# A change to a kernel

A Trainium2 kernel in raw Bass. Each change is traced through the code before it is run; then its result is given, and at the end why.

## The inputs

From the reference program:

~~~python
D_MODEL = 1024
BATCH = 1
SEQ = 1024
DEPTH = 1
HEAD_DIM = 64
FOX_HEADS = 8
FOX_WIDTH = FOX_HEADS * HEAD_DIM
MLSTM_HEADS = 8
MLSTM_QK_DIM = 32
MLSTM_V_DIM = 64
MLSTM_QK_WIDTH = MLSTM_HEADS * MLSTM_QK_DIM
MLSTM_V_WIDTH = MLSTM_HEADS * MLSTM_V_DIM
MIX_WIDTH = FOX_WIDTH + MLSTM_V_WIDTH
CONV_WIDTH = 4
FOX_BLOCK = 128
MLSTM_CHUNK = 64
SPLIT_WIDTHS = (FOX_WIDTH, FOX_WIDTH, FOX_WIDTH, FOX_HEADS,
                MLSTM_QK_WIDTH, MLSTM_QK_WIDTH, MLSTM_V_WIDTH,
                MLSTM_HEADS, MLSTM_HEADS, MLSTM_V_WIDTH)
IN_PROJ_WIDTH = sum(SPLIT_WIDTHS)
N_EXPERTS = 32
TOP_K = 4
D_EXPERT = D_MODEL
SWIGLU_ALPHA = 1.702
SWIGLU_LIMIT = 7.0
MOE_BLOCK = 128
NORM_EPS = 1e-5
kernel_name = "hymba_fox_mlstm_moe_layer"
_drawn_inputs = setup_inputs
def setup_inputs(seed: int = 0) -> dict:
    key = jax.random.key(seed)
    ks = jax.random.split(key, 20)
    n = jax.random.normal
    L = DEPTH
    return {
        "x": n(ks[0], (BATCH, SEQ, D_MODEL), jnp.float32),
        "attn_norm_w": 1.0 + 0.02 * n(ks[1], (L, D_MODEL), jnp.float32),
        "w_in": n(ks[2], (L, D_MODEL, IN_PROJ_WIDTH), jnp.float32) * D_MODEL ** -0.5,
        "fox_f_bias": 3.0 + 0.5 * n(ks[3], (L, FOX_HEADS), jnp.float32),
        "fox_q_norm_w": 1.0 + 0.02 * n(ks[4], (L, HEAD_DIM), jnp.float32),
        "fox_k_norm_w": 1.0 + 0.02 * n(ks[5], (L, HEAD_DIM), jnp.float32),
        "fox_out_norm_w": 1.0 + 0.02 * n(ks[6], (L, FOX_WIDTH), jnp.float32),
        "mlstm_conv_w": 0.5 * n(ks[7], (L, CONV_WIDTH, 2 * MLSTM_QK_WIDTH), jnp.float32),
        "mlstm_i_bias": 0.1 * n(ks[8], (L, MLSTM_HEADS), jnp.float32),
        "mlstm_f_bias": 3.0 + 0.5 * n(ks[9], (L, MLSTM_HEADS), jnp.float32),
        "mlstm_out_norm_w": 1.0 + 0.02 * n(ks[10], (L, MLSTM_V_WIDTH), jnp.float32),
        "w_out": n(ks[11], (L, MIX_WIDTH, D_MODEL), jnp.float32) * MIX_WIDTH ** -0.5,
        "moe_norm_w": 1.0 + 0.02 * n(ks[12], (L, D_MODEL), jnp.float32),
        "router_w": n(ks[13], (L, D_MODEL, N_EXPERTS), jnp.float32) * D_MODEL ** -0.5,
        "router_b": 0.01 * n(ks[14], (L, N_EXPERTS), jnp.float32),
        "expert_w_gate_up": n(ks[15], (L, N_EXPERTS, D_MODEL, 2 * D_EXPERT), jnp.float32) * D_MODEL ** -0.5,
        "expert_b_gate_up": 0.01 * n(ks[16], (L, N_EXPERTS, 2 * D_EXPERT), jnp.float32),
        "expert_w_down": n(ks[17], (L, N_EXPERTS, D_EXPERT, D_MODEL), jnp.float32) * D_EXPERT ** -0.5,
        "expert_b_down": 0.01 * n(ks[18], (L, N_EXPERTS, D_MODEL), jnp.float32),
    }
def setup_inputs(seed=0):
    import zlib
    import numpy as np
    out = dict(_drawn_inputs(seed))
    spreads = {}
    factors = {'mlstm_i_bias': 8.0, 'expert_b_gate_up': 8.0, 'expert_b_down': 8.0}
    for name, (base, spread) in spreads.items():
        noise = np.random.default_rng([zlib.crc32(name.encode()), seed]).standard_normal(out[name].shape)
        drawn = base * np.exp(spread * noise) if base else spread * noise
        out[name] = __import__('jax').numpy.asarray(drawn.astype(out[name].dtype))
    for name, factor in factors.items():
        out[name] = (out[name] * factor).astype(out[name].dtype)
    return out
~~~

## The kernel

This version passes the check below. Parts that the changes do not touch are left out, as marked.

~~~python
import math
import concourse.bass as bass
from concourse import mybir
P = 128
D = 1024
S = 1024
TT = S // P
KT = D // P
H = 8
HD = 64
QK = 32
AUG = HD + 2
SC = 2 * HD
VA = HD + 1
NE = 32
TOPK = 4
CH = 512
# ... lines 18 to 28 left out
GU = 4
HC = CH // 2
C_FQ, C_FK, C_FV, C_FF, C_MQ, C_MV, C_MI, C_MF, C_MO = 0, 512, 1024, 1536, 1544, 2056, 2568, 2576, 2584
def layer_kernel(nc, A, out):
# ... lines 33 to 36 left out
    KB = 1024
    A_X = base
    A_W = A_X + 64 * KB
    A_RAW = A_W + 64 * KB
    A_E = A_RAW + 48 * KB
    class Region:
        def __init__(self, at, size):
            self.at, self.end = at, at + size
        def take(self, name, shape, dt=f32):
            n = 4
            for d in shape[1:]:
                n *= d
            t = nc.alloc_sbuf_tensor_at(name, shape, dt, offset=self.at)
            self.at += (n + 63) // 64 * 64
            assert self.at <= self.end, name
            return t
    rx = Region(A_X, 64 * KB)
    XH = rx.take("XH", [P, KT, S], f32r)
# ... lines 55 to 62 stand in the diff
    RAW = Region(A_RAW, 48 * KB).take("RAW", [P, 3, KT, CH])
    left = nc.sbuf_usable_end - A_E
    ext = Region(A_E, left)
    ident = ext.take("ident", [P, P])
    A_CONST = ext.at
    ones = ext.take("ones", [P, P])
    before = ext.take("before", [P, P])
    causal = ext.take("causal", [P, P])
# ... lines 71 to 84 left out
    MY = Region(A_RAW, 16 * KB).take("MY", [P, TT, CH])
# ... lines 86 to 99 left out
    r1c = Region(A_RAW + 32 * KB, 16 * KB)
    wb1 = r1c.take("wb1", [P, D])
    GH = r1c.take("GH", [P, KT, P], f32r)
# ... lines 103 to 108 stand in the diff
    kw = r2d.take("kw", [P, 2 * P])
    ysq = num.rearrange("p h c -> p (h c)")[:, 0:CH]
    cneg = Region(A_RAW, 4 * KB).take("cneg", [P, S], f32r)
# ... lines 112 to 131 left out
    ps = [bank_pairs[i // 2][:, (i % 2) * CH:(i % 2 + 1) * CH] for i in range(8)]
# ... lines 133 to 135 left out
        return nc.dram_tensor(name, shape, dt, kind="Internal").ap()
    dQ, dK, dC = dram("dQ", [S, 2 * CH]), dram("dK", [S, 2 * CH]), dram("dC", [2, H, S])
    dV, dMV, dMO = dram("dV", [S, CH]), dram("dMV", [S, CH]), dram("dMO", [S, CH])
# ... lines 139 to 148 left out
    def sem(name):
        held.append(nc.alloc_semaphore(name))
        return held[-1]
# ... lines 152 to 156 left out
    def tok(t):
        return slice(t * P, (t + 1) * P)
    def bc(ap, shape):
        return ap.broadcast_to(shape)
# ... lines 161 to 166 left out
        def link(ins):
            n[0] += 1
            ins.then_inc(s, 1)
            eng.wait_ge(s, n[0])
# ... lines 171 to 174 left out
    def transposes_of(pe, t, src, s_free, s_done):
        if t >= 2:
            pe.wait_ge(s_free, t - 1)
# ... lines 178 to 182 left out
    def hi_of(act, t, s_done, s_hi, to):
        act.wait_ge(s_done, t + 1)
        for g in range(2):
            ins = act.activation(to[:, 4 * g:4 * g + 4, tok(t)], ps[2 * (t % 2) + g][:].rearrange("p (k c) -> p k c", k=4), ACT.Copy)
        ins.then_inc(s_hi, 1)
    def lo_of(dve, t, s_hi, s_done, hi, lo):
        dve.wait_ge(s_hi, t + 1)
        for g in range(2):
            ins = dve.tensor_tensor(lo[:, 4 * g:4 * g + 4, tok(t)], ps[2 * (t % 2) + g][:].rearrange("p (k c) -> p k c", k=4),
                                    hi[:, 4 * g:4 * g + 4, tok(t)].bitcast(f32), ALU.subtract)
        ins.then_inc(s_done, 1)
    KINDS = ("mv", "qk", "mo", "q", "k", "v")
# ... lines 195 to 208 stand in the diff
    def slot(h):
        p = h - STEP0
        return (p // SLOTS_A_STEP, p % SLOTS_A_STEP) if p >= 0 else (None, p)
    AFTER = range(2 * NL, STEP0 + (TT + 1) * SLOTS_A_STEP)
    def stage12():
        s_x = [sem(f"s1_x{t}") for t in range(TT)]
        s_c, s_zero, s_gw, s_qkw = sem("s1_const"), sem("s1_zero"), sem("s1_gatew"), sem("s1_qkw")
        s_wb = sem("s1_wb")
        s_ss, s_rstd, s_xn, s_tp, s_hi, s_hT = (sem("s1_" + n) for n in ("ss", "rstd", "xn", "tp", "hi", "hT"))
        s_ghi, s_g = sem("s1_ghi"), sem("s1_g")
        s_raw = [sem(f"s1_raw{q}") for q in range(4)]
        s_whi, s_w, s_wused = sem("s1_whi"), sem("s1_w"), sem("s1_wused")
        s_out = sem("s1_out")
        s_free = {"dve": sem("s1_freed_dve"), "act": sem("s1_freed_act")}
# ... lines 223 to 228 stand in the diff
        s_u, s_cw, s_v, s_ow, s_mo = s2("u"), s2("convw"), [s2("v0"), s2("v1")], s2("outw"), [s2("mo0"), s2("mo1")]
        s_qzero, s_qz, s_uz, s_sel, s_init = s2("qzero"), s2("qz"), s2("uz"), s2("sel"), s2("init")
        s_cv, s_sg, s_qk, s_kt, s_ktok = s2("conv"), s2("sig"), s2("qkt"), s2("kt"), s2("ktok")
# ... lines 232 to 236 left out
        def staged_wait(eng, i):
            if i >= SR:
                if STAGED[i - SR] in NORMED:
                    eng.wait_ge(s_lq, NORMED[STAGED[i - SR]] + 1)
                else:
                    stored(eng, STAGED[i - SR])
        def stored(eng, x):
            i = STAGE_OF[x]
            eng.wait_ge(s_sent[i % SR], 16 * len([y for y in STAGED[i % SR:i + 1:SR] if y not in NORMED]))
        with nc.Block() as block:
            @block.sync
            def _(sp):
# ... lines 249 to 251 left out
                def store(x):
                    kind, j = x
                    i = STAGE_OF[x]
                    if kind in ("q", "k"):
                        sp.wait_ge(s_lq, NORMED[x] + 1)
                        sp.dma_start((dQ if kind == "q" else dK)[tok(j), :], parts[:].bitcast(f32).rearrange("p h a d -> p (h a d)")).then_inc(s_hsent, 16)
                        return
                    sp.wait_ge(s_free["act"], FREED[OUT_OF[x]][1])
                    to = {"v": dV, "mv": dMV, "mo": dMO}[kind]
                    sp.dma_start(to[tok(j), :], stage[:, i % SR].rearrange("p h c -> p (h c)")).then_inc(s_sent[i % SR], 16)
# ... lines 262 to 272 left out
                def piece(t, s):
                    if t is None:
# ... lines 275 to 281 left out
                        if s == -1:
                            sp.wait_ge(s_cn, 2)
                            sp.dma_start(dC[0], cneg[0:H].bitcast(f32)).then_inc(s_dC, 16)
                            sp.dma_start(dC[1], cneg2[0:H].bitcast(f32)).then_inc(s_dC, 16)
# ... lines 286 to 290 left out
                    elif t < TT:
# ... lines 292 to 295 left out
                        if s == 4:
                            if t >= 2:
# ... lines 298 to 303 stand in the diff
                    sp.dma_start(xin[:, t], x2[tok(t), :]).then_inc(s_x[t], 16)
                    if t <= 4:
                        q = t - 1
                        sp.dma_start(RW[:, 2 * q:2 * q + 2], w_in[:, 2 * q:2 * q + 2, COLS[0]:COLS[0] + CH]).then_inc(s_raw[q], 16)
                sp.wait_ge(s_zero, 1)
# ... lines 309 to 316 left out
                for j in range(TT):
                    if j == 1:
                        sp.wait_ge(s_w, 4)
                        weights(1)
                    store(("mv", j))
                sp.wait_ge(s_w, 8)
                weights(2)
                for u in range(NL):
                    n, j = LATE[u]
                    if j == 1 and n + 1 < len(KINDS):
                        sp.wait_ge(s_w, 4 * (n + 1))
                        weights(n + 1)
# ... lines 329 to 340 stand in the diff
            def _(pool):
                link = chain(pool, "s1_pool")
                pool.memset(ident[:], 0.0)
# ... lines 344 to 410 left out
                def piece(t, s):
                    if t is None:
                        if s == -2:
                            exponents(0)
                        return
                    if s == 5 and t + 1 < TT:
                        exponents(t + 1)
                    if s == 1 and t < TT:
                        weigh_keys(t)
# ... lines 420 to 426 stand in the diff
                    if last in NORMED:
                        scale(last)
                    piece(*slot(2 * u + 1))
# ... lines 430 to 432 left out
            def _(act):
                link = chain(act, "s1_act")
                def split_hi(n, q):
                    act.wait_ge(s_raw[q], 16 * (n + 1))
                    if n >= 1:
                        if q < 3:
                            act.wait_ge(s_wused, 3 * (n - 1) + q + 1)
                        else:
                            act.wait_ge(s_out, OUT_OF[KINDS[n - 1], TT - 1] + 1)
                    act.activation(WH1[:, 2 * q:2 * q + 2], RW[:, 2 * q:2 * q + 2], ACT.Copy).then_inc(s_whi, 1)
# ... lines 443 to 467 left out
                def piece(t, s):
# ... lines 469 to 512 left out
                for j in range(TT):
# ... lines 514 to 520 left out
                    act.activation(U[:, j // 2, 3 + (j % 2) * CH:3 + (j % 2 + 1) * CH], ps[4 + o % RING][:], ACT.Copy).then_inc(s_free["act"], 1)
# ... lines 522 to 524 left out
                act.activation(cneg[0:H], R[0:H], ACT.Copy, scale=-1.0).then_inc(s_cn, 1)
                for b in range(2):
                    act.wait_ge(s_tr, b + 1)
                    act.activation(TR[:, 4 * b:4 * b + 4, :].rearrange("p t c -> p (t c)"), ps[b][:], ACT.Copy).then_inc(s_e, 1)
                sigmoid(2)
                sigmoid(3)
                def rounded(x):
# ... lines 532 to 534 left out
                        act.wait_ge(s_dM, 16)
                        act.wait_ge(s_cn, 2)
# ... lines 537 to 548 stand in the diff
                            split_hi(n + 1, 2 * hf)
                            split_hi(n + 1, 2 * hf + 1)
                    if kind in ("q", "k"):
                        o = OUT_OF[kind, j]
                        act.wait_ge(s_out, o + 1)
                        i = NORMED[kind, j]
                        if i >= 1:
# ... lines 556 to 561 stand in the diff
            @block.vector
            def _(dve):
                link = chain(dve, "s1_dve")
                def split_lo(n, q):
                    dve.wait_ge(s_whi, 4 * n + q + 1)
                    ks = slice(2 * q, 2 * q + 2)
                    dve.tensor_tensor(WL1[:, ks], RW[:, ks], WH1[:, ks].bitcast(f32), ALU.subtract).then_inc(s_w, 1)
                def conv(c):
                    dve.wait_ge(s_u_freed, FREED[OUT_OF["qk", 2 * c + 1]][1])
# ... lines 571 to 627 left out
                def piece(t, s):
                    if t is None:
                        return
                    if t < TT:
                        if s == 2:
                            from_before(t)
                            weigh(t)
                        if s == 4:
                            numerator(t)
                        if s == 5:
                            state(t)
                        if s == 6:
                            quotient(t)
                    if s == 3 and t >= 1:
                        squares(t - 1)
# ... lines 643 to 702 left out
                dve.scalar_tensor_tensor(out=cneg2[0:H], in0=R[0:H], scalar=-1.0, in1=cneg[0:H].bitcast(f32), op0=ALU.mult, op1=ALU.subtract).then_inc(s_cn, 1)
# ... lines 704 to 706 left out
                dve.tensor_tensor(ex[:, 0], MB[:, 0:TT], TR[:, :, 64:64 + H], ALU.subtract)
                dve.tensor_tensor(ex[:, 1], TR[:, :, 32:32 + H], MB[:, 1:], ALU.subtract)
                dve.tensor_tensor(ex[:, 2], MB[:, 0:TT], MB[:, 1:], ALU.subtract)
# ... lines 710 to 716 stand in the diff
                            normed(last)
# ... lines 718 to 724 stand in the diff
                        sums(x)
                for h in AFTER:
                    piece(*slot(h))
            @block.tensor
            def _(pe):
                def group(x, between=None):
                    kind, j = x
                    o = OUT_OF[x]
                    n = KINDS.index(kind)
                    if o >= RING:
                        e, c = FREED[o - RING]
                        pe.wait_ge(s_free[e], c)
                    b = ps[4 + o % RING]
                    for k in range(KT):
                        if between is not None and k % 4 == 0:
                            between(k // 4)
                        if j == 0 and k % 2 == 0:
                            pe.wait_ge(s_w, 4 * n + k // 2 + 1)
                        if kind == "qk":
                            c, cols = tok(j // 2), slice((j % 2) * CH, (j % 2 + 1) * CH)
                            last = mm3(pe, b[:], WH1[:, k, c], WL1[:, k, c], XH[:, k, cols], XL[:, k, cols], k == 0, k == KT - 1)
                        else:
                            last = mm3(pe, b[:], XH[:, k, tok(j)], XL[:, k, tok(j)], WH1[:, k], WL1[:, k], k == 0, k == KT - 1)
                        if j == TT - 1 and k in (1, 3, 5):
                            last.then_inc(s_wused, 1)
                    last.then_inc(s_out, 1)
# ... lines 751 to 753 left out
                def keys(t):
                    if t == 0:
                        pe.wait_ge(s_e, 2)
                        pe.wait_ge(s_exin, 1)
                        pe.wait_ge(s_qk, 4)
                        pe.wait_ge(s_init, 1)
                    else:
                        pe.wait_ge(s_C, t)
                    for g in range(2):
                        last = pe.transpose(ps[2 + g][:, CH - P:CH], QKT[:, 2 + g, tok(t)], ident[:])
                    last.then_inc(s_kt, 1)
# ... lines 765 to 789 left out
                def piece(t, s):
                    if t is None:
                        if s == -4:
                            pe.wait_ge(s_R, 1)
                            for b in range(2):
                                for i in range(4):
                                    last = pe.transpose(ps[b][:, i * P:(i + 1) * P], R[:, tok(4 * b + i)], ident[:])
                                last.then_inc(s_tr, 1)
                        if s == -3:
                            pe.wait_ge(s_e, 2)
                            pe.matmul(ps[2][:, 0:TT * H], last_row[:], TR[:, :, 64:64 + H], start=True, stop=True).then_inc(s_mb, 1)
                    elif t < TT:
                        if s == 1:
                            keys(t)
                        if s == 2:
                            from_state(t)
                            scores(t)
                        if s == 4:
                            from_chunk(t)
                        if s == 5:
                            update(t)
# ... lines 811 to 819 left out
                for g in range(2):
                    o = OUT_OF["g", g]
                    e, c = FREED[o - RING]
                    pe.wait_ge(s_free[e], c)
                    cols = slice(g * CH, (g + 1) * CH)
                    for k in range(KT):
                        last = mm3(pe, ps[4 + o % RING][:], GH[:, k], GL[:, k], XH[:, k, cols], XL[:, k, cols], k == 0, k == KT - 1)
# ... lines 827 to 838 stand in the diff
    r3r = Region(A_RAW + 32 * KB, 16 * KB)
    qks = [r3r.take("qks0", [P, 2, H, 2, HD]), Region(A_RAW + 24 * KB, 8 * KB).take("qks1", [P, 2, H, 2, HD])]
    OE = r3r.take("OE", [P, 2, CH])
# ... lines 842 to 844 left out
    r3e = Region(E0, left - (E0 - A_E))
    VT = r3e.take("VT", [P, TT, H, VA])
    hots = Region(r3e.at, 4 * KB).take("hots", [P, H, P])
    PR = r3e.take("PR", [P, 2, CH])
# ... lines 849 to 857 stand in the diff
    zeros = r3e.take("zeros", [P, 2 * P])
    NMX = TT * H
# ... lines 860 to 871 left out
        return (5 + k, u % 7 // 2) if u < 21 and u % 7 % 2 == 0 else None
    def rows_after(u):
# ... lines 874 to 883 stand in the diff
    for u_ in range(NU):
        if prepared_after(u_):
            TURNS.append(("prep", *prepared_after(u_)))
# ... lines 887 to 891 left out
    TURN_OF = {x: n for n, x in enumerate(TURNS)}
    BY_ACT = {x: n for n, x in enumerate(x for x in TURNS if x[0] != "out")}
    s_wr = [[nc.alloc_semaphore(f"s4_raw{c}{q}") for q in range(4)] for c in range(2)]
    def load_out_weights(sp):
        for c in range(2):
            for q in range(4):
                sp.dma_start(WRAW[c][:, 2 * q:2 * q + 2], w_out[:, 2 * q:2 * q + 2, c * CH:(c + 1) * CH]).then_inc(s_wr[c][q], 16)
    def stage3():
# ... lines 900 to 905 stand in the diff
        s_whi = s3("whi")
        s_oe, s_o, s_sq, s_fsum, s_mix = s3("oe"), s3("o"), s3("sq"), s3("fsum"), s3("mix")
        with nc.Block() as block:
            @block.sync
# ... lines 910 to 932 stand in the diff
                sp.dma_start(fw[:], A["fox_out_norm_w"][0].partition_broadcast(P)).then_inc(s_fw, 16)
# ... lines 934 to 939 stand in the diff
                sp.wait_ge(s_filled, 16 * (SLOTS // P - S * TOPK // P))
# ... lines 941 to 955 stand in the diff
                    pool.tensor_copy(KA[0:HD, 4 * g:4 * g + 4, tok(t)], KB_[0:HD, 4 * g:4 * g + 4, tok(t)]).then_inc(s_ka, 1)
                def head(n):
                    return MIX[:, 4 * (n // H):4 * (n // H) + 4, (n % H) * HD:(n % H + 1) * HD]
# ... lines 959 to 963 left out
                def finish(n):
# ... lines 965 to 967 left out
                    link(inv_root(pool, link, fsum[:, n % 2], fsum[:, n % 2], HD))
                    link(pool.tensor_tensor(head(n), head(n), bc(fsum[:, n % 2].unsqueeze(2), [P, 4, HD]), ALU.mult))
                    pool.tensor_tensor(head(n), head(n), bc(fw[:, (n % H) * HD:(n % H + 1) * HD].unsqueeze(1), [P, 4, HD]), ALU.mult).then_inc(s_mix, 1)
# ... lines 971 to 982 stand in the diff
                        keys(*x)
                    n = turned_after(u)
                    if n is not None:
# ... lines 986 to 992 left out
            def _(act):
                def prepared(t, i):
                    n = TURN_OF["prep", t, i]
                    act.wait_ge(s_T, n + 1)
# ... lines 997 to 1012 stand in the diff
                    act.wait_ge(s_S, u + 1)
# ... lines 1014 to 1016 left out
                def out_of(n):
                    act.wait_ge(s_pv, [u for u in LASTS if LASTS[u] == n][0] + 1)
                    if n >= 2:
# ... lines 1020 to 1030 stand in the diff
                rows(3)
                exponent(0)
                for u in range(NU):
# ... lines 1034 to 1042 left out
                    if q is not None:
                        act.wait_ge(s_wr[0][q], 16)
                        act.activation(WH[:, 0, 2 * q:2 * q + 2], WRAW[0][:, 2 * q:2 * q + 2], ACT.Copy).then_inc(s_whi, 1)
                out_of(NHEAD - 1)
            @block.vector
            def _(dve):
                link = chain(dve, "s3_dve")
                def queries(t, i):
                    g = i % 2
                    dve.wait_ge(s_ta, BY_ACT["prep", t, i] + 1)
                    dve.tensor_copy(QA[0:HD, t // 4, 4 * g:4 * g + 4, tok(t % 4)], QB[HD:P, t // 4, 4 * g:4 * g + 4, tok(t % 4)]).then_inc(s_qa, 1)
                def biggest(t, h):
                    v = t * H + h
                    dve.wait_ge(s_mx, v + 1)
                    if t >= 2 and h == 0:
                        dve.wait_ge(s_mcol, t - 1)
                    s_in = ps[v % 2][:, 0:(t + 1) * P] if t < 4 else pair(0, (t + 1) * P)
                    dve.tensor_reduce(nmax[:, t % 2, h:h + 1], s_in, X, ALU.max, negate=True).then_inc(s_nmax, 1)
                    if h == H - 1:
                        dve.wait_ge(s_nmax, v + 1)
                        if t >= 2:
# ... lines 1064 to 1070 stand in the diff
                    b = ps[6 + k % 2][:, 0:4 * VA].rearrange("p (t c) -> p t c", t=4)
                    link(dve.reciprocal(rl[:, n % 2], b[:, :, HD]))
                    dve.tensor_tensor(MIX[:, 4 * (n // H):4 * (n // H) + 4, (n % H) * HD:(n % H + 1) * HD], b[:, :, 0:HD],
                                      bc(rl[:, n % 2].unsqueeze(2), [P, 4, HD]), ALU.mult).then_inc(s_o, 1)
                def sums(n):
                    dve.wait_ge(s_sq, n + 1)
# ... lines 1077 to 1092 stand in the diff
                    x = prepared_after(u)
                    if x and x[1] >= 2:
                        queries(*x)
# ... lines 1096 to 1107 left out
            def _(pe):
                def free_turn(n):
                    if n >= 2:
                        x = TURNS[n - 2]
                        if x in BY_ACT:
                            pe.wait_ge(s_ta, BY_ACT[x] + 1)
                        else:
# ... lines 1115 to 1124 stand in the diff
                    v = t * H + h
                    if t < 4 and v >= 2:
# ... lines 1127 to 1146 stand in the diff
                    n = CH - c0
                    if u >= 2:
# ... lines 1149 to 1154 stand in the diff
                    if j >= 4 * s:
                        last = pe.matmul(o[:, 0:P], identR[:], causTR[:], start=False, stop=True)
                    last.then_inc(s_S, 1)
                def values(u):
# ... lines 1159 to 1166 stand in the diff
                    pe.matmul(ps[4 + n % 2][0:VA, c0:CH], VT[:, j, h], PR[:, u % 2, 0:CH - c0], start=j == 0, stop=j == 4 * s + 3).then_inc(s_pv, 1)
                def turn_out(n):
                    k = TURN_OF["out", n]
                    pe.wait_ge(s_oe, n + 1)
                    free_turn(k)
                    for t in range(4):
# ... lines 1173 to 1187 stand in the diff
                rows(3)
                scores(0)
# ... lines 1190 to 1290 left out
    HK = KT // 2
    TOP = ALPHA * LIMIT / (1.0 + math.exp(-ALPHA * LIMIT))
    s_raw = [nc.alloc_semaphore(f"s6_raw{i}") for i in range(3)]
    s_hi, s_w = nc.alloc_semaphore("s6_hi"), nc.alloc_semaphore("s6_w")
    s_ic, s_xg = nc.alloc_semaphore("s6_ic"), [nc.alloc_semaphore(f"s6_xg{h}") for h in range(2)]
    def load(sp, c, e):
        for g in range(2):
            if c < GU:
                dst = RAW[:, c % 3, :, g * HC:(g + 1) * HC]
                src = w_gu[bass.ds(e, 1), :, :, g * D + c * HC:g * D + (c + 1) * HC]
            else:
                dst = RAW[:, c % 3, g * HK:(g + 1) * HK]
                src = w_dn[bass.ds(e, 1), :, g * HK:(g + 1) * HK, (c - GU) * CH:(c - GU + 1) * CH]
# ... lines 1304 to 1321 left out
    def stage4():
# ... lines 1323 to 1327 left out
        s_whi, s_wlo, s_out, s_x1, s_ss, s_rs, s_h2, s_T, s_h2T, s_l, s_lg = (s4(n) for n in ("hi", "w", "out", "x1d", "ss", "rs", "h2", "T", "h2T", "l", "lg"))
# ... lines 1329 to 1331 left out
        s_it, s_one, s_sel, s_rank, s_one_r, s_tok_r, s_one_u, s_list, s_e = (s5(n) for n in ("iota", "ones", "sel", "rank", "one_r", "tok_r", "one_u", "list", "exp"))
# ... lines 1333 to 1335 left out
        with nc.Block() as block:
# ... lines 1337 to 1560 left out
            def _(pe):
                def mixed(t):
                    if t >= 1:
                        pe.wait_ge(s_mlo, t)
                    for k in range(KT):
                        src = MIX[:, t, k * P:(k + 1) * P] if k < 4 else MY[:, t, (k - 4) * P:(k - 3) * P]
# ... lines 1567 to 2072 left out
~~~

## The check

Each version is built for the chip and then run in the instruction-level simulator with its race detector on. The run must end, and the outputs must be finite and agree with the reference within bounds. A version can fail by a data race, a semaphore race, a deadlock, NaN or inf, wrong values, a read of memory that it has not written, or a refusal by the build. The simulator fills memory that was never written with NaN and refuses most reads of bytes that still belong to an earlier tile. The race detector takes semaphore waits and drains, with what follows from them, as order. Queue order serves between TensorE's matmuls and transposes, except in the row-tile case below; on another engine it does not order a compute instruction's write after an earlier compute instruction's read, whatever the distance. It also counts as data races, when nothing orders them, two engines on one PSUM bank and 32-partition quadrant, reads included; two matmuls from different row tiles of one tiling mode into one bank and quadrant; and two Pool instructions in which different Q7 cores both read or both write the same 16 partitions, the cores being counted from each operand's start partition. A wait on an engine's compute instruction covers its earlier compute instructions. Most reads of SBUF or PSUM bytes last written under another tensor's name are refused, padding included.

## Change 1, to the kernel above

~~~diff
--- before.py
+++ after.py
@@ -55,8 +55,10 @@
     XL = rx.take("XL", [P, KT, S], f32r)
     r1w = Region(A_W, 48 * KB)
     WH1 = r1w.take("WH1", [P, KT, CH], f32r)
+    RW = r1w.take("RW", [P, KT, CH])
     WL1 = r1w.take("WL1", [P, KT, CH], f32r)
-    RW = r1w.take("RW", [P, KT, CH])
+    QRAW = Region(A_W + 16 * KB, 12 * KB).take("QRAW", [P, 3, H, 2, HD])
+    KRAW = [Region(A_W + 28 * KB, 4 * KB).take("KRAW0", [P, H, 2, HD])]
     rw = Region(A_W, 64 * KB)
     WH = rw.take("WH", [P, 2, KT, CH], f32r)
     WL = rw.take("WL", [P, 2, KT, CH], f32r)
@@ -103,6 +105,12 @@
     GL = r1c.take("GL", [P, KT, P], f32r)
     R = r1c.take("R", [P, S])
     parts = Region(A_RAW + 44 * KB, 4 * KB).take("parts", [P, H, 2, HD], f32r)
+    KRAW.append(Region(A_RAW + 44 * KB, 4 * KB).take("KRAW1", [P, H, 2, HD]))
+    r3x = Region(A_X, 128 * KB)
+    KA = r3x.take("KA", [P, H, S], f32r)
+    KB_ = r3x.take("KB", [P, H, S], f32r)
+    CROW, MROW, STK = HD, HD + 2, HD + 2 + 2 * H
+    EARLY = 5
     r2d = Region(A_RAW + 32 * KB + 64, 12 * KB - 64)
     MBC = r2d.take("MBC", [P, 2, H, P])
     num = r2d.take("num", [P, H, VA])
@@ -195,14 +203,23 @@
     COLS = (C_MV, C_MQ, C_MO, C_FQ, C_FK, C_FV)
     LATE = [(n, j) for n in range(2, len(KINDS)) for j in range(TT)]
     NL = len(LATE)
-    OUTS = [("mv", j) for j in range(TT)] + [("g", 0), ("g", 1)] + [("qk", j) for j in range(TT)] + [(KINDS[n], j) for n, j in LATE]
+    def late(u):
+        return (KINDS[LATE[u][0]], LATE[u][1])
+    def early_keys(u):
+        kind, j = late(u)
+        return j - 2 if kind == "v" and 2 <= j < EARLY + 2 else None
+    OUTS = [("mv", j) for j in range(TT)] + [("g", 0), ("g", 1)] + [("qk", j) for j in range(TT)]
+    for u in range(NL):
+        if early_keys(u) is not None:
+            OUTS += [("kt", (early_keys(u), g)) for g in range(2)]
+        OUTS.append(late(u))
     OUT_OF = {x: i for i, x in enumerate(OUTS)}
-    READER = {"g": "dve", "q": "dve", "k": "dve", "v": "act", "mv": "act", "qk": "act", "mo": "act"}
+    READER = {"kt": "act", "g": "dve", "q": "dve", "k": "dve", "v": "act", "mv": "act", "qk": "act", "mo": "act"}
     RING = 4
     FREED = []
     for i, (kind, _) in enumerate(OUTS):
         FREED.append((READER[kind], len([x for x in OUTS[:i + 1] if READER[x[0]] == READER[kind]])))
-    STAGED = [x for x in OUTS if x[0] not in ("g", "qk")]
+    STAGED = [x for x in OUTS if x[0] not in ("g", "qk", "kt")]
     STAGE_OF = {x: i for i, x in enumerate(STAGED)}
     NORMED = {x: i for i, x in enumerate(x for x in OUTS if x[0] in ("q", "k"))}
     STEP0, SLOTS_A_STEP = 4, 7
@@ -223,6 +240,7 @@
         s_sq, s_ssq, s_rsq = sem("s1_sq"), sem("s1_ssq"), sem("s1_rsq")
         s_hq, s_lq, s_hsent, s_cn, s_dC = (sem("s1_" + n) for n in ("hq", "lq", "hsent", "cneg", "dC"))
         s_scaled, s_sent = sem("s1_scaled"), [sem(f"s1_sent{i}") for i in range(SR)]
+        s_kraw, s_qraw, s_kaug = [sem("s1_kraw0"), sem("s1_kraw1")], sem("s1_qraw"), sem("s1_kaug")
         s_e, s_ln, s_tr, s_R = (sem("s1_" + n) for n in ("e", "ln", "tr", "R"))
         def s2(n):
             return sem("s2_" + n)
@@ -298,6 +316,30 @@
                                 sp.wait_ge(s_mow, t - 1)
                             stored(sp, ("mo", t))
                             sp.dma_start(MOS[:, t % 2], dMO[tok(t), :]).then_inc(s_mo[t % 2], 16)
+                def raw_keys(t):
+                    if t == 1:
+                        sp.wait_ge(s_hsent, 16 * len(NORMED))
+                    if t >= 2:
+                        sp.wait_ge(s_out, OUT_OF["kt", (t - 2, 1)] + 1)
+                    sp.dma_start(KRAW[t % 2][:].rearrange("p h a d -> p (h a d)"), dK[tok(t), :]).then_inc(s_kraw[t % 2], 16)
+                def raw_rows(j):
+                    if j == 0:
+                        sp.wait_ge(s_w, 4 * len(KINDS))
+                        sp.wait_ge(s_hsent, 16 * (TT + 1))
+                        raw_keys(0)
+                        for t in range(3):
+                            sp.dma_start(QRAW[:, t].rearrange("p h a d -> p (h a d)"), dQ[tok(t), :]).then_inc(s_qraw, 16)
+                    if j == 1:
+                        raw_keys(1)
+                    if 3 <= j < EARLY + 1:
+                        raw_keys(j - 1)
+                    if 3 <= j < EARLY + 3:
+                        t = j - 3
+                        sp.wait_ge(s_free["act"], FREED[OUT_OF["kt", (t, 1)]][1])
+                        sp.dma_start(KA[0:HD, :, tok(t)].bitcast(f32), KB_[0:HD, :, tok(t)].bitcast(f32)).then_inc(s_kaug, 16)
+                    if j == 4:
+                        sp.wait_ge(s_out, OUT_OF["v", 3] + 1)
+                        sp.dma_start(KA[CROW:CROW + 2, :, 0:CH].bitcast(f32), dC[:, :, 0:CH]).then_inc(s_kaug, 16)
                 sp.dma_start(xin[:, 0], x2[tok(0), :]).then_inc(s_x[0], 16)
                 sp.dma_start(wb1[:], A["attn_norm_w"][0].partition_broadcast(P)).then_inc(s_wb, 16)
                 for t in range(1, TT):
@@ -329,12 +371,15 @@
                     for h in (2 * u, 2 * u + 1):
                         piece(*slot(h))
                     if u >= 2:
-                        store(OUTS[OUT_OF["mo", 0] + u - 2])
-                store(OUTS[-2])
-                store(OUTS[-1])
+                        store(late(u - 2))
+                    if KINDS[n] == "v":
+                        raw_rows(j)
+                store(late(NL - 2))
+                store(late(NL - 1))
                 for h in AFTER:
                     piece(*slot(h))
-                sp.wait_ge(s_hsent, 16 * len(NORMED))
+                sp.wait_ge(s_qraw, 48)
+                sp.wait_ge(s_kaug, 16 * (EARLY + 1))
                 for i in range(SR):
                     sp.wait_ge(s_sent[i], 16 * len([y for y in STAGED[i::SR] if y not in NORMED]))
             @block.gpsimd
@@ -420,7 +465,7 @@
                     if s == 4 and t >= 1:
                         finish(t - 1)
                 for u in range(NL):
-                    last = OUTS[OUT_OF["mo", 0] + u - 1] if u >= 1 else None
+                    last = late(u - 1) if u >= 1 else None
                     if last in NORMED:
                         root(last)
                     piece(*slot(2 * u))
@@ -537,12 +582,17 @@
                     else:
                         act.wait_ge(s_hsent, 16 * i)
                     act.activation(parts[:, :, 0 if x[0] == "k" else 1], stage[:, STAGE_OF[x] % SR], ACT.Copy).then_inc(s_hq, 1)
+                def keys_out(t):
+                    for g in range(2):
+                        o = OUT_OF["kt", (t, g)]
+                        act.wait_ge(s_out, o + 1)
+                        act.activation(KB_[:, 4 * g:4 * g + 4, tok(t)], ps[4 + o % RING][:].rearrange("p (h c) -> p h c", h=4), ACT.Copy).then_inc(s_free["act"], 1)
                 for u in range(NL):
                     n, j = LATE[u]
                     kind = KINDS[n]
                     for hf in range(2):
                         piece(*slot(2 * u + hf))
-                        before_last = OUTS[OUT_OF["mo", 0] + u - 2]
+                        before_last = late(u - 2) if u >= 2 else None
                         if hf == 1 and before_last in NORMED:
                             rounded(before_last)
                         if j == TT - 1 and n + 1 < len(KINDS):
@@ -556,6 +606,8 @@
                             act.wait_ge(s_ssq, i)
                         act.activation(sq[:], ps[4 + o % RING][:], ACT.Square).then_inc(s_sq, 1)
                     else:
+                        if early_keys(u) is not None:
+                            keys_out(early_keys(u))
                         evict((kind, j), ACT.Sigmoid if kind == "mo" else ACT.Copy)
                 for h in AFTER:
                     piece(*slot(h))
@@ -710,7 +762,7 @@
                 dve.tensor_scalar(ex[:, 3], TR[:, :, 96:96 + H], -1.0, None, ALU.mult).then_inc(s_exin, 1)
                 for u in range(NL):
                     n, j = LATE[u]
-                    x, last = (KINDS[n], j), OUTS[OUT_OF["mo", 0] + u - 1]
+                    x, last = (KINDS[n], j), late(u - 1) if u >= 1 else None
                     for hf in range(2):
                         piece(*slot(2 * u + hf))
                         if hf == 0 and last in NORMED:
@@ -718,7 +770,7 @@
                         if j == TT - 1 and n + 1 < len(KINDS):
                             split_lo(n + 1, 2 * hf)
                             split_lo(n + 1, 2 * hf + 1)
-                    before_last = OUTS[OUT_OF["mo", 0] + u - 2]
+                    before_last = late(u - 2) if u >= 2 else None
                     if before_last in NORMED:
                         rest(before_last)
                     if x in NORMED:
@@ -827,12 +879,21 @@
                     last.then_inc(s_out, 1)
                 for j in range(TT):
                     group(("qk", j))
+                def turn_keys(t):
+                    pe.wait_ge(s_kraw[t % 2], 16 * (t // 2 + 1))
+                    for g in range(2):
+                        o = OUT_OF["kt", (t, g)]
+                        e, c = FREED[o - RING]
+                        pe.wait_ge(s_free[e], c)
+                        for i in range(4):
+                            last = pe.transpose(ps[4 + o % RING][:, i * P:(i + 1) * P], KRAW[t % 2][:, 4 * g + i].rearrange("p a d -> p (a d)"), ident[:])
+                        last.then_inc(s_out, 1)
+                def inside(u, hf):
+                    piece(*slot(2 * u + hf))
+                    if hf == 1 and early_keys(u) is not None:
+                        turn_keys(early_keys(u))
                 for u in range(NL):
-                    n, j = LATE[u]
-                    group((KINDS[n], j), lambda hf: piece(*slot(2 * u + hf)))
-    r3x = Region(A_X, 128 * KB)
-    KA = r3x.take("KA", [P, H, S], f32r)
-    KB_ = r3x.take("KB", [P, H, S], f32r)
+                    group(late(u), lambda hf: inside(u, hf))
     QA = r3x.take("QA", [P, 2, H, CH], f32r)
     QB = r3x.take("QB", [P, 2, H, CH], f32r)
     MIX = Region(A_RAW + 16 * KB, 16 * KB).take("MIX", [P, TT, CH])
@@ -849,9 +910,7 @@
     identR = r3e.take("identR", [P, P], f32r)
     causR = r3e.take("causR", [P, P], f32r)
     causTR = r3e.take("causTR", [P, P], f32r)
-    MROW, CROW = HD, HD + 2 * H
-    STK = CROW + 2
-    mcol = r3e.take("mcol", [P, 2, CROW], f32r)
+    mcol = r3e.take("mcol", [P, 2, STK], f32r)
     nmax = r3e.take("nmax", [P, 2, H])
     rl = r3e.take("rl", [P, 2, 4])
     fsum = r3e.take("fsum", [P, 2, 4])
@@ -874,10 +933,10 @@
         return 4 + u // 7 - 1 if u in (8, 15, 22, 29) else None
     def turned_after(u):
         return LASTS.get(u - 2)
-    TURNS = [("prep", t, i) for t in range(2) for i in range(4)]
+    TURNS = [("prep", t, i) for t in range(2) for i in (2, 3)]
     for t_ in range(4):
         if t_ + 2 <= 4:
-            TURNS.extend(("prep", t_ + 2, i) for i in range(4))
+            TURNS.extend(("prep", t_ + 2, i) for i in (2, 3))
         if t_ >= 1:
             TURNS.append(("rows", t_ - 1))
     TURNS.append(("rows", 3))
@@ -900,6 +959,7 @@
         def s3(n):
             return sem("s3_" + n)
         s_ld, s_vl = [[s3(f"ld{i}{b}") for b in range(2)] for i in range(2)], [s3("vl0"), s3("vl1")]
+        s_one = s3("one")
         s_fw, s_aug, s_const, s_hots, s_zero, s_filled, s_vt = (s3(n) for n in ("outw", "aug", "const", "hots", "zero", "filled", "vt"))
         s_T, s_ta, s_ka, s_qa = s3("T"), s3("turn_act"), s3("ka"), s3("qa")
         s_mx, s_nmax, s_mcol, s_S, s_P, s_pv = s3("mx"), s3("nmax"), s3("mcol"), s3("S"), s3("P"), s3("pv")
@@ -910,23 +970,18 @@
             def _(sp):
                 def tile(t):
                     for i, src in ((0, dK), (1, dQ)):
-                        if t >= 2:
-                            sp.wait_ge(s_T, TURN_OF["prep", t - 2, 2 * i + 1] + 1)
+                        if i == 0 and t < EARLY:
+                            continue
+                        if t >= 5:
+                            sp.wait_ge(s_T, TURN_OF["prep", t - 2, 2 * i + 1 if t >= EARLY + 2 else 3] + 1)
                         sp.dma_start(qks[t % 2][:, i].rearrange("p h a d -> p (h a d)"), src[tok(t), :]).then_inc(s_ld[i][t % 2], 16)
-                tile(0)
-                for a in range(2):
-                    sp.dma_start(KA[CROW + a:CROW + a + 1].bitcast(f32).rearrange("p h s -> p (h s)"), dC[a:a + 1].rearrange("a h s -> a (h s)")).then_inc(s_aug, 16)
-                sp.dma_start(QA[CROW:CROW + 2].bitcast(f32).rearrange("p s h (r c) -> p (s h r) c", c=P), bc(ones[CROW:CROW + 2].unsqueeze(1), [2, 16 * H // 2, P])).then_inc(s_aug, 16)
-                tile(1)
-                sp.wait_ge(s_zero, 1)
-                sp.dma_start(QA[MROW:CROW].bitcast(f32).rearrange("p s h (r c) -> p (s h r) c", c=2 * P), bc(zeros[MROW:CROW].unsqueeze(1), [2 * H, 4 * H, 2 * P])).then_inc(s_aug, 16)
+                tile(3)
+                tile(4)
+                sp.dma_start(KA[CROW:CROW + 2, :, CH:S].bitcast(f32), dC[:, :, CH:S]).then_inc(s_aug, 16)
                 sp.wait_ge(s_hots, 1)
                 for h in range(H):
-                    sp.dma_start(KA[MROW:CROW, h].bitcast(f32).rearrange("p (r c) -> p r c", c=P), bc(hots[MROW:CROW, h].unsqueeze(1), [2 * H, TT, P])).then_inc(s_aug, 16)
+                    sp.dma_start(KA[MROW:STK, h].bitcast(f32).rearrange("p (r c) -> p r c", c=P), bc(hots[MROW:STK, h].unsqueeze(1), [2 * H, TT, P])).then_inc(s_aug, 16)
                 for t in range(TT):
-                    if t % 2 == 0 and t // 2 + 2 < TT:
-                        if t >= 2:
-                            tile(t // 2 + 1)
                     if t >= 2:
                         sp.wait_ge(s_vt, t - 1)
                     sp.dma_start(OE[:, t % 2], dV[tok(t), :]).then_inc(s_vl[t % 2], 16)
@@ -934,6 +989,8 @@
                 for t in range(5, TT):
                     tile(t)
                 for b in range(S * TOPK // P, SLOTS // P):
+                    if b == S * TOPK // P:
+                        sp.wait_ge(s_zero, 1)
                     sp.dma_start(dY[b * P:(b + 1) * P, :].rearrange("p (a c) -> p a c", a=4), bc(zeros[:].unsqueeze(1), [P, 4, 2 * P])).then_inc(s_filled, 16)
                 sp.wait_ge(s_S, UNIT_OF[1, H // 2, 0])
                 load_out_weights(sp)
@@ -941,15 +998,15 @@
             @block.gpsimd
             def _(pool):
                 link = chain(pool, "s3_pool")
-                pool.memset(zeros[:], 0.0).then_inc(s_zero, 1)
+                pool.tensor_copy(causR[:], causal[:])
+                pool.tensor_copy(identR[:], ident[:]).then_inc(s_const, 1)
                 link(pool.memset(hots[:], 0.0))
                 for at in (MROW, MROW + H):
                     link(pool.affine_select(out=hots[:], in_=hots[:], compare_op=ALU.not_equal, fill=1.0,
                                             base=-at, pattern=[[-1, H], [0, P]], channel_multiplier=1))
                 pool.sem_inc(s_hots, 1)
-                pool.tensor_copy(identR[:], ident[:])
-                pool.tensor_copy(causR[:], causal[:])
                 pool.tensor_copy(causTR[:], causalT[:]).then_inc(s_const, 1)
+                pool.memset(zeros[:], 0.0).then_inc(s_zero, 1)
                 pool.memset(VT[:, :, :, HD:VA], 1.0)
                 def keys(t, g):
                     pool.wait_ge(s_ta, BY_ACT["prep", t, g] + 1)
@@ -971,12 +1028,8 @@
                 def values_in(t):
                     pool.wait_ge(s_vl[t % 2], 16 * (t // 2 + 1))
                     pool.tensor_copy(VT[:, t, :, 0:HD], OE[:, t % 2].rearrange("p (h d) -> p h d", h=H)).then_inc(s_vt, 1)
-                for t in range(5):
-                    for g in range(2):
-                        keys(t, g)
-                    if t < TT // 2:
-                        values_in(2 * t)
-                        values_in(2 * t + 1)
+                for t in range(TT):
+                    values_in(t)
                 for u in range(NU):
                     x = prepared_after(u)
                     if x and x[1] < 2:
@@ -997,16 +1050,16 @@
                     g = i % 2
                     src = ps[6 + n % 2][:].rearrange("p (h c) -> p h c", h=4)
                     if i < 2:
-                        dst = KB_[:, 4 * g:4 * g + 4, tok(t)]
-                    else:
-                        dst = QB[:, t // 4, 4 * g:4 * g + 4, tok(t % 4)]
-                    act.activation(dst, src, ACT.Copy).then_inc(s_ta, 1)
+                        act.activation(KB_[:, 4 * g:4 * g + 4, tok(t)], src, ACT.Copy).then_inc(s_ta, 1)
+                        return
+                    ins = act.activation(QB[:, t // 4, 4 * g:4 * g + 4, tok(t % 4)], src, ACT.Copy)
+                    if t < 4:
+                        ins = act.activation(QA[0:HD, t // 4, 4 * g:4 * g + 4, tok(t % 4)], src[HD:P], ACT.Copy)
+                    ins.then_inc(s_ta, 1)
                 def rows(t):
                     n = TURN_OF["rows", t]
                     act.wait_ge(s_T, n + 1)
-                    if t == 0:
-                        act.wait_ge(s_aug, 16 * (4 + H))
-                    act.activation(QA[MROW:CROW, t // 4, :, tok(t % 4)], bc(ps[6 + n % 2][MROW:CROW, 0:P].unsqueeze(1), [2 * H, H, P]), ACT.Copy).then_inc(s_ta, 1)
+                    act.activation(QA[CROW:STK, t // 4, :, tok(t % 4)], bc(ps[6 + n % 2][CROW:STK, 0:P].unsqueeze(1), [STK - CROW, H, P]), ACT.Copy).then_inc(s_ta, 1)
                 def exponent(u):
                     s, h, j = UNITS[u]
                     n = CH - P * max(0, j - 4 * s)
@@ -1020,11 +1073,11 @@
                         act.wait_ge(s_T, TURN_OF["out", n - 2] + 1)
                     act.activation(OE[0:VA, n % 2], ps[4 + n % 2][0:VA], ACT.Copy).then_inc(s_oe, 1)
                 for t in range(2):
-                    for i in range(4):
+                    for i in (2, 3):
                         prepared(t, i)
                 for t in range(4):
                     if t + 2 <= 4:
-                        for i in range(4):
+                        for i in (2, 3):
                             prepared(t + 2, i)
                     if t >= 1:
                         rows(t - 1)
@@ -1064,7 +1117,7 @@
                             dve.wait_ge(s_T, TURN_OF["rows", t - 2] + 1)
                         m = mcol[:, t % 2, MROW:MROW + H]
                         link(dve.tensor_copy(m, nmax[:, t % 2]))
-                        dve.tensor_tensor(mcol[:, t % 2, MROW + H:CROW], nmax[:, t % 2], m.bitcast(f32), ALU.subtract).then_inc(s_mcol, 1)
+                        dve.tensor_tensor(mcol[:, t % 2, MROW + H:STK], nmax[:, t % 2], m.bitcast(f32), ALU.subtract).then_inc(s_mcol, 1)
                 def outputs(n):
                     k = TURN_OF["out", n]
                     dve.wait_ge(s_T, k + 1)
@@ -1077,16 +1130,15 @@
                     if n >= 2:
                         dve.wait_ge(s_mix, n - 1)
                     dve.tensor_reduce(fsum[:, n % 2], sq4[:, n % 2], X, ALU.add).then_inc(s_fsum, 1)
+                dve.memset(QA[CROW:CROW + 2, 0].bitcast(f32), 1.0).then_inc(s_one, 1)
                 link(dve.memset(mcol[:].bitcast(f32), 0.0))
-                for t in range(2):
-                    for i in (2, 3):
-                        queries(t, i)
+                link(dve.memset(mcol[:, :, CROW:CROW + 2].bitcast(f32), 1.0))
                 for t in range(4):
                     for h in range(H):
                         biggest(t, h)
-                    if t + 2 <= 4:
-                        for i in (2, 3):
-                            queries(t + 2, i)
+                for i in (2, 3):
+                    queries(4, i)
+                dve.memset(QA[CROW:CROW + 2, 1].bitcast(f32), 1.0).then_inc(s_one, 1)
                 for u in range(NU):
                     for v in maxima_after(u):
                         biggest(4 + v // H, v % H)
@@ -1115,10 +1167,12 @@
                             pe.wait_ge(s_o, x[1] + 1)
                 def prepare(t, i):
                     n = TURN_OF["prep", t, i]
-                    pe.wait_ge(s_ld[i // 2][t % 2], 16 * (t // 2 + 1))
+                    if t >= 3:
+                        pe.wait_ge(s_ld[i // 2][t % 2], 16 * ((t - (3 if i >= 2 else EARLY)) // 2 + 1))
                     free_turn(n)
                     for h in range(4):
-                        src = qks[t % 2][:, i // 2, 4 * (i % 2) + h].rearrange("p a d -> p (a d)")
+                        raw = qks[t % 2][:, i // 2] if t >= 3 else QRAW[:, t]
+                        src = raw[:, 4 * (i % 2) + h].rearrange("p a d -> p (a d)")
                         last = pe.transpose(ps[6 + n % 2][:, h * P:(h + 1) * P], src, ident[:])
                     last.then_inc(s_T, 1)
                 def maximum(t, h):
@@ -1127,20 +1181,26 @@
                         pe.wait_ge(s_nmax, v - 1)
                     if t >= 4:
                         pe.wait_ge(s_nmax, v)
+                    if t == 4 and h == 0:
+                        pe.wait_ge(s_one, 2)
                     if h % 4 == 0:
-                        pe.wait_ge(s_ka, 2 * t + h // 4 + 1)
-                        pe.wait_ge(s_qa, 2 * t + h // 4 + 1)
-                    q = QA[0:STK, t // 4, h, tok(t % 4)]
+                        if t >= EARLY:
+                            pe.wait_ge(s_ka, 2 * (t - EARLY) + h // 4 + 1)
+                        if t >= 4:
+                            pe.wait_ge(s_qa, 2 * (t - 4) + h // 4 + 1)
+                        else:
+                            pe.wait_ge(s_ta, BY_ACT["prep", t, 2 + h // 4] + 1)
+                    q = QA[0:MROW, t // 4, h, tok(t % 4)]
                     for g in range(t // 4 + 1):
                         n = min((t + 1) * P - g * CH, CH)
                         o = ps[v % 2] if t < 4 else ps[g]
-                        pe.matmul(o[:, 0:n], q, KA[0:STK, h, g * CH:g * CH + n], start=True, stop=g < t // 4)
+                        pe.matmul(o[:, 0:n], q, KA[0:MROW, h, g * CH:g * CH + n], start=True, stop=g < t // 4)
                     pe.matmul(o[:, n - P:n], identR[:], causR[:], start=False, stop=True).then_inc(s_mx, 1)
                 def rows(t):
                     n = TURN_OF["rows", t]
                     pe.wait_ge(s_mcol, t + 1)
                     free_turn(n)
-                    pe.transpose(ps[6 + n % 2][0:CROW, 0:P], mcol[:, t % 2].bitcast(f32), ident[:]).then_inc(s_T, 1)
+                    pe.transpose(ps[6 + n % 2][0:STK, 0:P], mcol[:, t % 2].bitcast(f32), ident[:]).then_inc(s_T, 1)
                 def scores(u):
                     s, h, j = UNITS[u]
                     c0 = P * max(0, j - 4 * s)
@@ -1149,6 +1209,9 @@
                         pe.wait_ge(s_P, u - 1)
                     if h == 0 and j == 0:
                         pe.wait_ge(s_ta, BY_ACT["rows", 4 * s + 3] + 1)
+                    if u == 0:
+                        pe.wait_ge(s_aug, 16 * (1 + H))
+                        pe.wait_ge(s_const, 2)
                     o = ps[2 + u % 2][:, 0:n]
                     pe.matmul(o, KA[0:STK, h, tok(j)], QA[0:STK, s, h, c0:CH], start=True, stop=False)
                     last = pe.matmul(o, KB_[:, h, tok(j)], QB[:, s, h, c0:CH], start=False, stop=j < 4 * s)
@@ -1159,8 +1222,8 @@
                     s, h, j = UNITS[u]
                     c0 = P * max(0, j - 4 * s)
                     n = s * H + h
-                    if u == 0:
-                        pe.wait_ge(s_vt, TT)
+                    if h == 0:
+                        pe.wait_ge(s_vt, j + 1)
                     if j == 0 and n >= 2:
                         pe.wait_ge(s_oe, n - 1)
                     pe.wait_ge(s_P, u + 1)
@@ -1173,15 +1236,15 @@
                         last = pe.transpose(ps[6 + k % 2][:, t * VA:(t + 1) * VA], OE[0:VA, n % 2, tok(t)], ident[0:VA, 0:VA])
                     last.then_inc(s_T, 1)
                 for t in range(2):
-                    for i in range(4):
+                    for i in (2, 3):
                         prepare(t, i)
                 pe.wait_ge(s_const, 1)
-                pe.wait_ge(s_aug, 16 * (4 + H))
+                pe.wait_ge(s_one, 1)
                 for t in range(4):
                     for h in range(H):
                         maximum(t, h)
                     if t + 2 <= 4:
-                        for i in range(4):
+                        for i in (2, 3):
                             prepare(t + 2, i)
                     if t >= 1:
                         rows(t - 1)
~~~

### Trace

1. The hunks in order.
 - RW moves to A_W+16K and WL1 to A_W+32K. QRAW (12 KB) and KRAW0 (4 KB) lie over RW.
 - KRAW1 lies over `parts`. KA and KB_ are named early, over XH and XL. CROW=64, MROW=66, STK=82, EARLY=5.
 - OUTS gains "kt" entries; READER, STAGED and `late` follow.
 - New semaphores are s_kraw, s_qraw, s_kaug. SP gains `raw_keys` and `raw_rows`; its loop and final waits change.
 - Pool, Activation and Vector use `late`. Activation gains `keys_out`, PE gains `turn_keys`.
 - mcol is widened to 82 columns. TURNS keeps only i=2,3 for the early preps.
 - Stage 3 gains s_one. SP's `tile`, aug and zero DMAs are reordered or removed, as are Pool's constants, keys and values.
 - Activation writes QA directly. `rows` covers CROW:STK. Vector writes ones.
 - PE waits change in prepare, maximum, scores and values (s_vt).

2. RW overlay. Who still reads RW when SP loads KRAW0 and QRAW? At v, j=0, SP executes `sp.wait_ge(s_w, 4 * len(KINDS))`, which is 24. `split_lo(5, 3)` is increment 24 and itself waits on s_whi, so both readers are finished. QRAW ends at 16+12=28K and KRAW0 at 32K, where WL1 starts. Closed.

3. DRAM sources. dK tile 0 needs normed item 8 (q0..q7, k0), so `16 * (TT + 1)` = 144 fits. The stores are serial, because Activation waits s_hsent 16*i before refilling `parts`. KRAW1 waits for 256; k7's store is issued earlier in that same iteration (u=NL-7). Closed.

4. Ring. Around v3 the order is v1, kt00, kt01, v2, kt10, kt11, v3. Group v3 waits for kt01 to be freed; kt10 waits for v1. Activation frees kt(t,0), kt(t,1), v(t+2), as FREED counts them. PE increments s_out for both kt items at k=4, before v's last matmul, as OUTS orders them. Banks differ within any four entries. No fault.

5. Can SP and PE deadlock? PE's turn_keys(2) in v4 needs raw_keys(2), issued by SP in v3 after kt(0,1) from v2. raw_keys(4), at j=5, waits kt(2,1) from v4 and serves v6. The printed dependencies point backwards.

6. XL and XH overlays. keys_out(t) writes KB_[:, :, tok(t)] over XL after s_out reaches kt(t,g), and PE's queue places v(t) before that. The copy to KA[0:64, :, tok(t)] waits for Activation to free kt(t,1). The gate rows for columns 0:512 wait for v3, the last reader of XH tok(3). s_kaug receives 5+1 increments, and SP's last wait is 96. The wait that orders dC's writes before this new read is in lines left out, so it stays open.

7. Stage 3 loads. K tiles 5,6,7 give parity counts 1,1,2, equal to `(t-5)//2+1`. Q tiles 3..7 give 1,1,2,2,3, equal to `(t-3)//2+1`. tile(7) waits prep(5,1) for K and prep(5,3) for Q; both keys exist. QRAW lies under QA[:,1], first written after queries(4), which waits on prep 4's Activation; PE ran prep 2 before that. Closed.

8. Augmented rows. The maximum uses rows 0:66: KA gates at 64,65 and QA ones. `rows` starts at partition 64 and writes 18 rows, with mcol columns 64,65 set to 1.0. No compute operand starts at partition 66; only DMAs do. scores(0) waits 16*(1+8)=144, so all hots DMAs have finished before exponent(0) overwrites their bytes as PR. s_const 2 covers causTR. s_one 2 precedes maximum(4,0). Order holds.

9. Pool's key copies shrink to t=5..7. s_ka is then 1 and 2 for t=5, matching `2 * (t - EARLY) + h // 4 + 1`. Vector's s_qa starts at t=4, also matching.

10. The s_vt wait. Before, `if u == 0: pe.wait_ge(s_vt, TT)`; now `if h == 0: pe.wait_ge(s_vt, j + 1)`. Are the VT reads covered? Head 0 asks for 1..4 in the first half and 1..8 in the second, and later heads follow on PE. VT itself is covered.

11. What else did the wait for 8 protect? V passes through OE: `sp.dma_start(OE[:, t % 2], dV[tok(t), :])`, then Pool's `tensor_copy(VT[:, t, :, 0:HD], OE[:, t % 2]...)`. Activation's out_of(n) also writes `OE[0:VA, n % 2]`. For n=0 its one wait is s_pv of head 0's last unit. That is unit 3, so s_pv ≥ 4; the s_T wait applies only from n=2. Formerly s_pv implied s_vt=8, hence all staging was finished. Now unit 3 implies only s_vt ≥ 4.

12. Does another chain restore this? PE prepares (5,0) after unit 0 and waits on s_ld, whose DMA SP issues after the V loop. In that loop SP's strongest wait, at t=7, is `sp.wait_ge(s_vt, t - 1)` = 6. That proves tiles 0..5 were copied, but not tiles 6 and 7. Tile 6 occupies OE[:,0] and tile 7 OE[:,1]. Issue of a later DMA does not complete the earlier ones: the Trainium skill's page "DMA: Bandwidth & Descriptors" says that only the full semaphore increment shows landed data, and that DMAs on one queue are not ordered. SP has no s_vt wait for 7 or 8 before tile(5).

13. A chain through Pool remains. s_ka for (5,0) comes after every values_in, but maximum(5,0) belongs to the tile after t=4, whose rows follow at u=8. Head 0's output depends only on unit 3. The unit loops on PE and Activation are partly left out, but out_of, values, values_in and the V loads are printed whole. Nothing shown orders Activation's write of OE[0:65,0] after Pool's read of tile 6. Out_of(1) meets tile 7 in OE[:,1], but behind the chain through Pool: PE runs maximum(5,0) at u=7, before values(7).

14. Weighing: the stage 1 overlays, ring counts and turn indices hold, apart from the unprinted dC wait. The OE slot has lost its ordering: V tile 6 against the first head output. It is missing on every schedule, so a detector that counts waits should report it before any wrong value matters. The forecast is a data race on OE.

Verdict before the run: it fails with a data race (chance of passing: 8 in 100).

### Result

The version failed with a data race.

~~~text
RaceCondition: Single-core race (core 0)
WRITE(OE_119) without proper synchronization with prior op READ(OE_119) which is Pool instruction #160, but this WRITE is only synchronized with Pool instructions through #159.
Prior Instruction I-3625 :  PL TensorCopy wait:S[s3_vl0]>=64 out=[dt.float32@VT_122_set+3120:[[4160, 128], [65, 8], [1, 64]]] in=[dt.float32@OE_119_set:[[1024, 128], [1, 512]]]  update:S[s3_vt]++1
Current Instruction I-3876 : ACT Activation wait:S[s3_pv]>=4 out=[dt.float32@OE_119_set:[[1024, 65], [1, 512]]] in=[dt.float32@banks4_5_set:[[1024, 65], [1, 512]], 0, 1, 0] func=ActivationFunctionType.Copy  update:S[s3_oe]++1
~~~

## Trying a fix

Steps 11 to 13 found this fault. The WRITE waiting `s3_pv` >= 4 is `out_of(0)`; Pool #160, waiting `s3_vl0` >= 64 = `16 * (6 // 2 + 1)`, is tile 6's copy. Activation needs order after tiles 6 and 7, and a wait in `out_of` keeps the early `values` waits.

~~~diff
--- before.py
+++ after.py
@@ -1069,4 +1069,6 @@
                     act.activation(PR[:, u % 2, 0:n], ps[2 + u % 2][:, 0:n], ACT.Exp).then_inc(s_P, 1)
                 def out_of(n):
+                    if n == 0:
+                        act.wait_ge(s_vt, TT)
                     act.wait_ge(s_pv, [u for u in LASTS if LASTS[u] == n][0] + 1)
                     if n >= 2:
~~~

With `s_vt` at 8, every Pool read of OE and every V load it waited for precedes `out_of(0)`; `out_of(1)` follows on Activation. The copies and V loads need nothing from the outputs, so no cycle arises, and 8 is the semaphore's final count. No space changes. The remaining risk is a later fault hidden by this one, such as an overlay or wait in left-out lines; the printed counts make a pass likely. Chance of passing: 82 in 100.

The patched version passed the check.

The pass confirms that the added wait closes the reported pair and that nothing else stops the check; the patched version was not run on a chip. It cures the fault and keeps the per-step waits in `values`. For `out_of(0)` a count of 7 would order tile 6, so the patch also gives up any overlap of that write with tile 7's copy. No run tested `out_of(1)` alone.

## Why change 1 failed

The rule comes from the message and the check: a write needs a semaphore path after an earlier read on another engine. Before the change, PE's wait at unit 0 for `s_vt` = `TT` supplied that path to Activation through `s_pv`.

A chip could be harmed: the Trainium skill's architecture page says that engines run independently and that unsynchronised access is a real hazard. Output data could enter `VT`.

The trace in hindsight. The forecast before the first run was right. Steps 11 and 12 decided it.

Step 7 is false in "first written after queries(4)". `queries(4, 2)` itself makes the first write to `QA[:, 1]`, after its `s_ta` wait; the order it claimed still holds.

Step 13's second pair, `out_of(1)` against tile 7, is not in the message, which reports one race. The patched version orders both pairs. Step 13 also leaned on unit loops partly left out; the failing run settles that they do not order `out_of(0)` after tile 6's copy.

Step 6's open doubt about `dC` rested on left-out lines. The patched version keeps that read, so the check accepts it.

To carry over. When a change weakens a wait for all of a producer's steps into one per step, list every buffer that the old wait protected, staging slots included, and check each later reader and writer of them against what the new, smaller count and the other waits still order.
